# A change to a kernel

A Trainium2 kernel in raw Bass. Each change is traced through the code before it is run; then its result is given, and at the end why.

## The inputs

From the reference program:

~~~python
D_MODEL = 1024
BATCH = 1
SEQ = 256
DEPTH = 2
DEC_BATCH = 8
DEC_SEQ = 8
PAST_LEN = 1024
PAGE_SIZE = 128
HEAD_DIM = 64
ATTN_W = D_MODEL // 2
N_Q_HEADS = ATTN_W // HEAD_DIM
N_KV_HEADS = N_Q_HEADS // 4
Q_GROUP = N_Q_HEADS // N_KV_HEADS
KV_W = N_KV_HEADS * HEAD_DIM
WINDOW = 128
BLOCK = 128
ROT_DIM = HEAD_DIM // 4
ROPE_THETA = 500000.0
SSM_W = D_MODEL - ATTN_W
SSM_GROUP_CH = 16
N_SSM_GROUPS = SSM_W // SSM_GROUP_CH
SSM_STATE = 64
DT_MIN = 1e-3
DT_MAX = 1e-1
MIX_W = ATTN_W + SSM_W
IN_W = ATTN_W + 2 * KV_W + ATTN_W + 2 * SSM_W
SPLIT_IDX = (ATTN_W, ATTN_W + KV_W, ATTN_W + 2 * KV_W, 2 * ATTN_W + 2 * KV_W,
             2 * ATTN_W + 2 * KV_W + SSM_W)
EPS = 1e-6
NEG_INF = -1e30
kernel_name = "hymba_swa_sink_s5_adaln_step"
~~~

The reference program's inputs, by name, type and shape:

~~~text
x_prompt: float32 [1, 256, 1024]
x_sample: float32 [8, 8, 1024]
cache_k: float32 [2, 8, 128, 2, 64]
cache_v: float32 [2, 8, 128, 2, 64]
state_ssm_re: float32 [2, 8, 32, 64]
state_ssm_im: float32 [2, 8, 32, 64]
c_prompt: float32 [1, 1024]
c_sample: float32 [8, 1024]
norm_g: float32 [2, 1024]
w_ada: float32 [2, 1024, 3072]
b_ada: float32 [2, 3072]
w_in: float32 [2, 1024, 2304]
attn_sinks: float32 [2, 8]
ssm_a_re: float32 [2, 32, 64]
ssm_a_im: float32 [2, 32, 64]
ssm_log_dt: float32 [2, 32]
ssm_b_re: float32 [2, 32, 64, 16]
ssm_b_im: float32 [2, 32, 64, 16]
ssm_c_re: float32 [2, 32, 16, 64]
ssm_c_im: float32 [2, 32, 16, 64]
ssm_d: float32 [2, 32, 16]
w_glu: float32 [2, 512, 512]
b_glu: float32 [2, 512]
w_out: float32 [2, 1024, 1024]
final_g: float32 [1024]
~~~

## The kernel

This version passes the check below. Parts that the changes do not touch are left out, as marked.

~~~python
from contextlib import ExitStack
import numpy as np
import concourse.bass as bass
from concourse import mybir
from concourse.alu_op_type import AluOpType as ALU
F32 = mybir.dt.float32
F32R = mybir.dt.float32r
ACT = mybir.ActivationFunctionType
AX = mybir.AxisListType
P = 128
D = 1024
KT = D // P
DEPTH = 2
SEQ = 256
NB = 8
T = 8
NS = NB * T
TOK = SEQ + NS
J = TOK // T
JP = SEQ // T
PAD = 16
NPAIR = 2 * J + PAD
HD = 64
NQ = 4
KV = 2
# ... lines 26 to 28 left out
GC = 16
NST = 64
G = 2 * NI
MT = 4
# ... lines 33 to 35 left out
CT = 1 + NB
# ... lines 37 to 45 left out
C_ID, C_ROT, C_COS, C_SIN = 0, 128, 256, 576
# ... lines 47 to 52 left out
ADA_SS, ADA_GATE = (0, 2, 1, 3), (4, 5)
AROW = 32
DENSE = ([f"u{m}" for m in range(4)] + [f"q{m}" for m in range(4)] + ["k", "v"]
         + [f"za{m}" for m in range(4)] + [f"zs{m}" for m in range(4)]
         + ["glu0", "glu1"] + [f"out{m}" for m in range(8)])
# ... lines 58 to 68 stand in the diff
def chunk_units(x):
    return [f"ss{4 * x + n}" if x < 4 else f"gate{4 * x - 16 + n}" for n in range(4)]
def ring_order():
    return ([(0, f"ss{m}") for m in range(2, 16)]
            + [(l, unit) for l in range(DEPTH) for unit in DENSE if unit not in EARLY[l]])
# ... lines 74 to 82 left out
AM_JOBS = [(0, f"am{x}") for x in range(4)] + [(own, f"am{x}") for own, x in CHUNKS]
ADA_JOBS = AM_JOBS[:4] + [(0, "sinks")] + AM_JOBS[4:]
TURNED_AFTER = ({"u3": (0, 1, 2, 3), "q0": (4, 5), "q1": (6,), "q2": (7,)},
                {"rms": (0, 1, 2, 3), "u1": (4, 5), "q1": (6,), "q2": (7,)})
# ... lines 87 to 89 left out
def work_jobs():
    jobs = [(0, "cT")] + [(0, f"xT{k}") for k in range(4)] + [(0, "rowsT")] + [(0, f"xT{k}") for k in range(4, KT)]
    for l in range(DEPTH):
        ahead = l + 1 < DEPTH
        jobs += [(l, "rms"), (l, "rb")]
        if l == 0:
            jobs += [(0, f"at{x}") for x in range(4)] + [(0, f"CT{n}") for n in range(4)]
        jobs += [(l, x) for x in ("WB0", "WB1", "WB2", "WB3", "WB4", "WB5", "rope0", "WB6", "rope1", "WB7", "h0",
                                  "rope2")]
        if ahead:
            jobs.append((l + 1, "at0"))
        jobs += [(l, f"S{n}") for n in range(8)]
        jobs += [(l, x) for x in (("kcT0", "kcT1", "rope3", "rope4", "vT", "K0") if l == 0 else
                                  ("kcT0", "kcT1", "K0", "rope3", "rope4", "vT"))]
        if ahead:
            jobs.append((l + 1, "at1"))
        jobs += [(l, x) for x in ("ktok", "sc00", "sc01", *[f"y{n}" for n in range(4)],
# ... lines 107 to 113 stand in the diff
def constants():
    c = np.zeros((P, C_END), np.float32)
    c[:, C_ID:C_ID + P] = np.eye(P, dtype=np.float32)
    half = ROT // 2
    inv = (np.float32(500000.0) ** (-np.arange(half, dtype=np.float32) / np.float32(half))).astype(np.float32)
# ... lines 119 to 121 left out
    for kv in range(KV):
        a = kv * HD
# ... lines 124 to 132 left out
    for half_b in range(2):
        m = np.full((P, WIN + NS), NEG, np.float32)
# ... lines 135 to 141 left out
class Ring:
# ... lines 143 to 149 left out
    def bank(self, l, job):
        return self.banks[self._at(l, job)[0]]
    def room(self, l, job):
        b, k = self._at(l, job)
        return self._emptied[b], k
    def ready(self, l, job):
        b, k = self._at(l, job)
        return self._filled[b], k + 1
# ... lines 158 to 160 left out
    def filled(self, l, job):
        return self._filled[self._at(l, job)[0]]
    def emptied(self, l, job):
        return self._emptied[self._at(l, job)[0]]
# ... lines 165 to 187 left out
    if unit in EARLY[l]:
# ... lines 189 to 194 left out
    if unit in EARLY[l]:
        return sum(unit in EARLY[x] for x in range(l + 1))
    return UNITS.index((l, unit)) // RAW + 1
def build(nc, a, out):
    ctx = ExitStack()
    with ctx:
# ... lines 201 to 206 left out
        ident = const[:, C_ID:C_ID + P]
# ... lines 208 to 214 left out
        h_hi = sb("h_hi", [P, KT, TOK], F32R)
# ... lines 216 to 232 left out
        P0 = R1[:, 0:1024].rearrange("p (v i k) -> p v i k", v=KV, i=NQ)
        P1 = R1[:, 1024:3072].rearrange("p (v i k) -> p v i k", v=KV, i=NQ)
# ... lines 235 to 238 left out
        WB = R2[:, :].rearrange("p (n r i q) -> p n r i q", n=4, r=2, i=4)
        PT = R2[:, 0:3072].rearrange("p (n v q) -> p n v q", n=3, v=KV)
        PTc = R2[:, 3072:3584].rearrange("p (v b q) -> p v b q", v=KV, b=2)
        PTn = R2[:, 3584:4096].rearrange("p (v b q) -> p v b q", v=KV, b=2)
# ... lines 243 to 270 left out
        gs = sb("gs", [P, MT, TOK])
# ... lines 272 to 336 left out
        work = Ring(banks[3:8], [sem(f"work_filled{b}") for b in range(5)],
                    [sem(f"work_emptied{b}") for b in range(5)], work_jobs())
# ... lines 339 to 360 left out
        max_ready, p_exp, p_ready = sem("max_ready"), sem("p_exp"), sem("p_ready")
        mixhi, mix_ready = sem("mixhi"), sem("mix_ready")
        y1_ready, y_sq, y_arg, y_tanh = sem("y1_ready"), sem("y_sq"), sem("y_arg"), sem("y_tanh")
        yg_ready, yghi, yglo = sem("yg_ready"), sem("yghi"), sem("yglo")
# ... lines 365 to 368 left out
        def _(sp):
# ... lines 370 to 372 left out
            def load(l, unit):
# ... lines 374 to 377 left out
                tiles = dst.rearrange("p (k c) -> p k c", k=KT)
# ... lines 379 to 381 left out
                elif kind in ("q", "za"):
                    for kv in reversed(range(KV)):
                        c0 = (0 if kind == "q" else COL_ZA) + kv * NQ * HD + m * HD
                        src = a["w_in"][l, :, c0:c0 + HD].rearrange("(k p) c -> p k c", p=P)
# ... lines 386 to 390 left out
                elif kind == "glu":
                    src = a["w_glu"][l, :, m * 2 * P:(m + 1) * 2 * P].rearrange("(k p) c -> p k c", p=P)
                    sp.dma_start(dst.rearrange("p (k c) -> p k c", k=MT), src).then_inc(landed, 16)
                else:
                    for kv in range(KV):
                        r0 = kv * NQ * HD
                        src = a["w_out"][l, r0:r0 + NQ * HD, m * P:(m + 1) * P].rearrange("(k p) c -> p k c", p=HD)
                        sp.dma_start(tiles[kv * HD:(kv + 1) * HD, 0:MT, :], src).then_inc(landed, 16)
                    src = a["w_out"][l, MT * P:, m * P:(m + 1) * P].rearrange("(k p) c -> p k c", p=P)
                    sp.dma_start(tiles[:, MT:KT, :], src).then_inc(landed, 16)
            def caches(l):
# ... lines 402 to 405 left out
                for r, name in enumerate(("state_ssm_re", "state_ssm_im")):
                    src = a[name][own].rearrange("o b (i h) p -> (o b i) (h p)", h=2)
                    sp.dma_start(h0[:, r, :], src).then_inc(h0_in, 16)
# ... lines 409 to 419 left out
            def load_quad(l, n):
                _, own, x = QUADS[l][n]
                if (own, x) == (1, 0):
                    sp.wait_ge(*proj.ready(0, "BT1"))
                    sp.wait_ge(sinks_turned, 1)
                elif (own, x) == (1, 3):
                    sp.wait_ge(*work.ready(l, "PTn"))
                else:
                    sp.wait_ge(*work.ready(l, "S7"))
                for unit in chunk_units(x):
                    load(own, unit)
# ... lines 431 to 482 left out
            sp.dma_start(sel, a["constants"][0:NQ, C_SEL:C_END]).then_inc(sinks_in, 16)
            with nc.allow_non_contiguous_dma(reason="16 numbers"):
                sp.dma_start(sinkc, a["attn_sinks"].rearrange("l (v i) -> i (l v)", i=NQ)).then_inc(sinks_in, 16)
            for own, unit in UNITS[14:]:
                load(own, unit)
                l = own
                if unit == EARLY_AT and l + 1 < DEPTH:
                    sp.wait_ge(*work.ready(l, "ss1"))
                    sp.wait_ge(gated, (l + 1) * MT)
                    for early in EARLY[l + 1]:
# ... lines 493 to 503 stand in the diff
                    if SKEW_AT[l][s] == unit:
                        skew(l, s)
            sp.wait_ge(cache_copied, DEPTH * 32)
        @block.tensor
        def _(pe):
# ... lines 509 to 513 left out
            for k in range(KT):
                ins = nc.tensor.transpose(b[:, k * CT:(k + 1) * CT], cexp[:, k * P:(k + 1) * P], ident[0:CT, 0:CT])
            ins.then_inc(work.filled(0, "cT"), 1)
            pe.wait_ge(x_in, 32)
            for k in range(KT):
                if k == 4:
                    pe.wait_ge(small_in, 16 * 8)
                    pe.wait_ge(ldt_wide, 1)
                    pe.wait_ge(*work.room(0, "rowsT"))
                    b = work.bank(0, "rowsT")
                    nc.tensor.transpose(b[:, 0:R_END], rowsP, ident[0:R_END, 0:R_END])
                    nc.tensor.transpose(b[:, P:P + 3 * W], rowsS, ident[0:3 * W, 0:3 * W])\
                        .then_inc(work.filled(0, "rowsT"), 1)
                pe.wait_ge(*work.room(0, f"xT{k}"))
# ... lines 528 to 531 left out
                ins.then_inc(work.filled(0, f"xT{k}"), 1)
            def turn_inputs_B():
                pe.wait_ge(b_in, 16 * 2)
                for n in range(2):
                    b = proj.bank(0, f"BT{n}")
                    for c in range(8):
                        src = Braw[:, n * 8 + c:2048:GC]
                        ins = nc.tensor.transpose(b[:, c * 64:(c + 1) * 64], src, ident[0:64, 0:64])
                    ins.then_inc(proj.filled(0, f"BT{n}"), 1)
            def turn_inputs_C():
                pe.wait_ge(c_in, 16 * 4)
                for n in range(4):
                    pe.wait_ge(*work.room(0, f"CT{n}"))
# ... lines 545 to 548 left out
                    ins.then_inc(work.filled(0, f"CT{n}"), 1)
            def turn_sinks():
                b = ada.bank(0, "sinks")
                pe.wait_ge(sinks_in, 48)
                pe.wait_ge(*ada.room(0, "sinks"))
                mm(b[:, 0:DEPTH * KV], sel, sinkc, True, True).then_inc(sinks_turned, 1)
            def sum_squares(l, job, layers):
                pe.wait_ge(*work.room(l, job))
# ... lines 557 to 564 left out
                ins.then_inc(work.filled(l, job), 1)
            def spread_root(l):
                pe.wait_ge(rstd_done, l + 1)
                pe.wait_ge(*work.room(l, "rb"))
# ... lines 569 to 571 left out
                ins.then_inc(work.filled(l, "rb"), 1)
            def modulation(l, unit):
                kind, m = unit.rstrip("0123456789"), int(unit.lstrip("abcdefghijklmnopqrstuvwxyz"))
                x, n = (0 if kind == "ss" else 4) + m // 4, m % 4
                if n == 0:
                    pe.wait_ge(*ada.room(l, f"am{x}"))
                b = ada.bank(l, f"am{x}")
                src = place(l, unit)
# ... lines 580 to 585 left out
            def turn_modulation(l, x):
                pe.wait_ge(*ada.taken(l, f"am{x}"))
                pe.wait_ge(*work.room(l, f"at{x}"))
                for q in range(4):
                    ins = nc.tensor.transpose(work.bank(l, f"at{x}")[:, q * P:(q + 1) * P], arow_of(l, x)[:, q * P:(q + 1) * P],
                                              ident)
                ins.then_inc(work.filled(l, f"at{x}"), 1)
# ... lines 593 to 645 left out
            for l in range(DEPTH):
# ... lines 647 to 712 left out
                def kernels():
# ... lines 714 to 722 left out
                    ins.then_inc(work.filled(l, "K0"), 1)
# ... lines 724 to 737 left out
                pe.wait_ge(*work.room(l, "ktok"))
# ... lines 739 to 741 left out
                nc.tensor.transpose(b[0:NS, P:2 * P], kT[:, SEQ:TOK], ident).then_inc(work.filled(l, "ktok"), 1)
# ... lines 743 to 745 left out
                for kv in range(KV):
                    rows = slice(kv * HD, (kv + 1) * HD)
                    job = f"sc0{kv}"
                    pe.wait_ge(*work.room(l, job))
                    for i in range(NQ):
                        ins = mm(work.bank(l, job)[:, i * P:(i + 1) * P], qT[rows, i, 0:P], kT[rows, 0:P], True, True)
                    ins.then_inc(work.filled(l, job), 1)
                def carried(n):
                    pe.wait_ge(*work.room(l, f"y{n}"))
# ... lines 755 to 761 left out
                def local(n):
# ... lines 763 to 770 left out
                    ins.then_inc(work.filled(l, f"y{n}"), 1)
# ... lines 772 to 781 left out
                for kv in range(KV):
                    rows = slice(kv * HD, (kv + 1) * HD)
                    for n in range(2):
                        job = f"sc1{2 * kv + n}"
                        pe.wait_ge(*work.room(l, job))
# ... lines 787 to 789 left out
                        ins.then_inc(work.filled(l, job), 1)
                for kv in range(KV):
                    rows = slice(kv * HD, (kv + 1) * HD)
                    job = f"ss{kv}"
                    pe.wait_ge(*work.room(l, job))
                    pe.wait_ge(*work.taken(l, "kcT0"))
                    pe.wait_ge(*work.taken(l, "kcT1"))
                    for hb in range(2):
                        o = work.bank(l, job)[:, hb * (WIN + NS):(hb + 1) * (WIN + NS)]
# ... lines 799 to 804 left out
                    ins.then_inc(work.filled(l, job), 1)
                turn_modulation(l, 4)
                pe.wait_ge(*work.room(l, "state"))
                pe.wait_ge(fin_ready, l + 1)
                b = work.bank(l, "state")
                for r in range(2):
                    nc.tensor.transpose(b[:, r * P:(r + 1) * P],
                                        fin[:, r, 1:1 + NB, :].rearrange("p b i -> p (b i)"), ident)
                for r in range(2):
                    ins = nc.tensor.transpose(b[0:NI, (2 + r) * P:(3 + r) * P], fin[:, r, 0, :], ident)
                ins.then_inc(work.filled(l, "state"), 1)
# ... lines 816 to 835 stand in the diff
                    pe.wait_ge(*proj.room(l, f"glu{m}"))
                    for k in range(MT):
                        if m == 0:
                            pe.wait_ge(yglo, l * MT + k + 1)
                        c0 = k * 2 * P + (m % 2) * P
# ... lines 841 to 846 stand in the diff
                for kv in range(KV):
                    for hb in range(2):
                        x = kv * 2 + hb
                        ins = nc.tensor.transpose(work.bank(l, "PTc")[:, x * P:(x + 1) * P], Ps[:, kv, hb, 0:WIN], ident)
                ins.then_inc(work.filled(l, "PTc"), 1)
                for kv in range(KV):
                    for hb in range(2):
                        x = kv * 2 + hb
                        ins = nc.tensor.transpose(work.bank(l, "PTn")[0:NS, x * P:(x + 1) * P], Ps[:, kv, hb, WIN:], ident)
                ins.then_inc(work.filled(l, "PTn"), 1)
                for job, parts in (("pv0", ((0, 0),)), ("pv1", ((1, 0), (2, 1)))):
                    pe.wait_ge(*work.room(l, job))
                    for n, _ in parts:
                        for kv in range(KV):
                            pe.wait_ge(*work.taken(l, f"PT{2 * n + kv}"))
                    for kv in range(KV):
                        for x, (n, tile) in enumerate(parts):
                            ins = mm(work.bank(l, job)[kv * HD:(kv + 1) * HD, :], vtok[:, tile, kv * HD:(kv + 1) * HD],
                                     PT[:, n, kv, :], x == 0, x == len(parts) - 1)
                    ins.then_inc(work.filled(l, job), 1)
                pe.wait_ge(*work.room(l, "pvs"))
                pe.wait_ge(*work.taken(l, "PTc"))
                pe.wait_ge(*work.taken(l, "PTn"))
# ... lines 870 to 878 left out
                ins.then_inc(work.filled(l, "pvs"), 1)
                def project_out(m, tiles, first, last):
                    unit = f"out{m}"
                    if first:
                        pe.wait_ge(used_of(l, unit), uses_at(l, unit))
                        pe.wait_ge(*proj.room(l, unit))
                    for k in tiles:
                        if m == 0:
                            pe.wait_ge(mix_ready, l * 7 + (k - MT + 1 if k >= MT else 7))
                        ins = split_passes(proj.bank(l, unit)[:, 0:TOK], unit, k, slice(k * P, (k + 1) * P), k,
                                           first and k == tiles[0], last and k == tiles[-1])
                    if last:
                        ins.then_inc(proj.filled(l, unit), 1)
# ... lines 892 to 900 left out
            def outputs(half):
                for tile in range(3):
                    job, rows = f"yT{3 * half + tile}", P if tile < 2 else NS
                    ring = output_ring(3 * half + tile)
                    pe.wait_ge(*ring.room(DEPTH, job))
# ... lines 906 to 909 left out
                    ins.then_inc(ring.filled(DEPTH, job), 1)
# ... lines 911 to 914 left out
        def _(act):
# ... lines 916 to 919 left out
            act.dma_start(xin[0:NS, 2, :], a["x_sample"].rearrange("b t d -> (b t) d")).then_inc(x_in, 16)
            act.wait_ge(cond_in, 32)
            fn(cexp, crow, ACT.Tanh, scale=0.5).then_inc(silu_c, 1)
            def first_rows(tiles):
                for k in tiles:
                    act.wait_ge(*work.ready(0, f"xT{k}"))
                    fn(xT[:, k, :], work.bank(0, f"xT{k}")[:, 0:TOK], ACT.Copy).then_inc(work.emptied(0, f"xT{k}"), 1)
# ... lines 927 to 930 left out
            def inputs_B():
                for n in range(2):
                    act.wait_ge(*proj.ready(0, f"BT{n}"))
                    src = proj.bank(0, f"BT{n}")[:, :].rearrange("p (c w) -> p w c", c=8)
                    for r in range(2):
                        dst = Bsb[:, :, r, :, n * 8:(n + 1) * 8]
                        ins = fn(dst, src[:, r * W:(r + 1) * W, :].rearrange("p (l i) c -> p l i c", l=DEPTH), ACT.Copy)
                        if r == 1:
                            ins.then_inc(proj.emptied(0, f"BT{n}"), 1)
                        else:
                            step.add(ins)
            def inputs_C():
                for n in range(4):
                    l, r = n // 2, n % 2
                    act.wait_ge(*work.ready(0, f"CT{n}"))
                    for h in range(2):
                        rows = slice(h * NST, (h + 1) * NST)
                        src = work.bank(0, f"CT{n}")[rows, :].rearrange("p (i h c) -> p i h c", h=2, c=GC)[:, :, h, :]
# ... lines 949 to 963 left out
            def hi_part(l, n):
                unit = DENSE[n]
                act.wait_ge(loaded_of(l, unit), loads_at(l, unit))
                if n >= HL or l:
                    before, old = (l, DENSE[n - HL]) if n >= HL else (l - 1, DENSE[n - HL])
                    if old.startswith("glu"):
                        act.wait_ge(*proj.ready(before, f"glu{2 * int(old[3:]) + 1}"))
                    else:
                        act.wait_ge(*proj.ready(before, old))
                fn(w_hi[:, n % HL, :], place(l, unit), ACT.Copy).then_inc(hi_done, 1)
# ... lines 974 to 977 left out
            def modulation_rows(l, x):
# ... lines 979 to 981 left out
                if n:
                    before, job = AM_JOBS[n - 1]
# ... lines 984 to 988 left out
            for l in range(DEPTH):
# ... lines 990 to 997 left out
                def turned_B(n):
                    act.wait_ge(*work.ready(l, f"WB{n}"))
                    src = work.bank(l, f"WB{n}")[:, :].rearrange("p (i q) -> p i q", i=4)
# ... lines 1001 to 1050 left out
                for n in range(8):
                    job, r, q = f"S{n}", n % 2, n // 2
                    act.wait_ge(*work.ready(l, job))
                    for h in range(2):
                        rows = slice(h * NST, (h + 1) * NST)
                        src = work.bank(l, job)[rows, 0:4 * NPAIR].rearrange(
                            "p (i x) -> p i x", i=4)[:, :, h * J:(h + 1) * J]
                        ins = fn(Ssb[rows, r, 4 * q:4 * q + 4, :], src, ACT.Copy)
                        if h == 1:
                            ins.then_inc(work.emptied(l, job), 1)
                        else:
                            step.add(ins)
                for n in range(2):
                    act.wait_ge(*work.ready(l, f"kcT{n}"))
                    fn(kcT[:, 4 * n:4 * n + 4, :], work.bank(l, f"kcT{n}")[:, :].rearrange("p (b w) -> p b w", b=4),
                       ACT.Copy).then_inc(work.emptied(l, f"kcT{n}"), 1)
                def kernel_rows():
                        act.wait_ge(*work.ready(l, "K0"))
                        for q in range(4):
# ... lines 1070 to 1072 left out
                            if q == 3:
                                ins.then_inc(work.emptied(l, "K0"), 1)
# ... lines 1075 to 1085 left out
                fn(vtok[0:NS, 2, :], work.bank(l, "vT")[0:NS, 2 * P:3 * P], ACT.Copy).then_inc(work.emptied(l, "vT"), 1)
                def gate(n, job):
                    act.wait_ge(*proj.ready(l, job))
                    if n >= 2:
                        before = f"za{n - 2}" if n - 2 < 4 else f"zs{n - 6}"
                        act.wait_ge(*proj.taken(l, before))
                    fn(ez[:, n % 2, :], proj.bank(l, job)[:, 0:TOK], ACT.Tanh, scale=0.5).then_inc(gate_tanh, 1)
# ... lines 1093 to 1102 left out
                fn(ktok[0:NS, 1, :], work.bank(l, "ktok")[0:NS, P:2 * P], ACT.Copy).then_inc(work.emptied(l, "ktok"), 1)
                step.wait()
                act.wait_ge(*work.taken(l, "ktok"))
                for prompt, sample, src, new in ((out[2], out[6], ktok, 1), (out[3], out[7], vtok, 2)):
                    act.dma_start(prompt[own].rearrange("o b w v d -> (o b w) (v d)"), src[:, new - 1, :])\
                        .then_inc(kv_stored, 16)
                    act.dma_start(sample[own, :, WIN - T:WIN].rearrange("o b t v d -> (o b) t (v d)"),
                                  src[0:NS, new, :]).then_inc(kv_stored, 16)
# ... lines 1111 to 1115 left out
                def exponentials(g):
                    buf, n = ((P0, NQ), (P1, NQ), (Ps, 2))[g]
                    act.wait_ge(max_ready, l * 3 + g + 1)
                    for v in range(KV):
                        for i in range(n):
                            x = v * n + i
                            fn(buf[:, v, i, :], buf[:, v, i, :], ACT.Exp, scale=SCALE, bias=sm[:, g, 1, x:x + 1],
                               accum_out=sm[:, g, 2, x:x + 1])
                    fn(sm[:, g, 3, 0:KV * n], sm[:, g, 3, 0:KV * n], ACT.Exp).then_inc(p_exp, 1)
                exponentials(0)
                act.wait_ge(fin_ready, l + 1)
                for n in range(4):
                    act.wait_ge(*work.ready(l, f"y{n}"))
                    src = work.bank(l, f"y{n}")[:, 0:4 * NPAIR].rearrange("p (q x) -> p q x", q=4)[:, :, 0:2 * J]
                    fn(Ysb[:, 8 * n:8 * n + 8, :].rearrange("p (q h) j -> p q (h j)", h=2), src, ACT.Copy).then_inc(work.emptied(l, f"y{n}"), 1)
                def gelu_square(m):
                    act.wait_ge(y1_ready, l * MT + m + 1)
                    if m >= 2:
                        act.wait_ge(yg_ready, l * MT + m - 1)
                    fn(ge[:, m % 2, :], ycp[:, m, :], ACT.Square).then_inc(y_sq, 1)
                def gelu_tanh(m):
                    act.wait_ge(y_arg, l * MT + m + 1)
                    fn(ge[:, m % 2, :], ge[:, m % 2, :], ACT.Tanh, scale=GELU_A * GELU_B).then_inc(y_tanh, 1)
                def gelu_hi(m):
                    act.wait_ge(yg_ready, l * MT + m + 1)
                    fn(h_hi[:, MT + m, :], yg[:, m, :], ACT.Copy, scale=0.5).then_inc(yghi, 1)
                def turned_probabilities(n):
                    act.wait_ge(*work.ready(l, f"PT{n}"))
                    fn(PT[:, n // 2, n % 2, :], work.bank(l, f"PT{n}")[:, :], ACT.Copy)\
                        .then_inc(work.emptied(l, f"PT{n}"), 1)
                for n in range(4):
                    act.wait_ge(*work.taken(l, f"y{n}"))
# ... lines 1148 to 1159 stand in the diff
                fn(stage[0:NI, 2:4, :], work.bank(l, "state")[0:NI, 2 * P:4 * P].rearrange("p (r q) -> p r q", r=2),
                   ACT.Copy).then_inc(work.emptied(l, "state"), 1)
                step.wait()
                act.wait_ge(*work.taken(l, "state"))
                for r in range(2):
                    act.dma_start(out[8 + r][own].rearrange("o b (i h) p -> (o b i) (h p)", h=2), stage[:, r, :])\
# ... lines 1166 to 1195 stand in the diff
                        act.wait_ge(*proj.ready(l, f"glu{m}"))
                        if m < 2:
                            act.wait_ge(*proj.taken(l, f"zs{2 + m}"))
                        else:
# ... lines 1200 to 1214 stand in the diff
                hi_part(l, 21)
                for job, toks in (("pv0", slice(0, P)), ("pv1", slice(P, SEQ)), ("pvs", slice(SEQ, TOK))):
                    act.wait_ge(*work.taken(l, job))
                    fn(h_hi[:, 0:MT, toks], ga[:, :, toks], ACT.Copy, scale=0.5).then_inc(mixhi, 1)
                for m in range(8):
                    if m < 6:
                        hi_part(l, 22 + m)
                    elif m == 6 and l + 1 < DEPTH:
                        hi_part(l + 1, 0)
# ... lines 1224 to 1231 left out
                if l + 1 < DEPTH:
                    hi_part(l + 1, 1)
# ... lines 1234 to 1238 left out
            for half in range(2):
                cols = slice(half * 512, (half + 1) * 512)
                for tile in range(3):
                    n, rows = 3 * half + tile, P if tile < 2 else NS
                    if n % 2 == 0:
                        ring = output_ring(n)
                        act.wait_ge(*ring.ready(DEPTH, f"yT{n}"))
                        fn(ybuf[0:rows, tile, cols], ring.bank(DEPTH, f"yT{n}")[0:rows, :], ACT.Copy,
                           scale=rstd[0:rows, 0, tile:tile + 1]).then_inc(ring.emptied(DEPTH, f"yT{n}"), 1)
# ... lines 1248 to 1251 left out
                act.dma_start(out[1].rearrange("b t d -> (b t) d")[:, cols], ybuf[0:NS, 2, cols]).then_inc(y_stored, 16)
            act.wait_ge(y_stored, 64)
        @block.vector
        def _(dve):
# ... lines 1256 to 1272 left out
            ts(cT[:, :, 0:CT], work.bank(0, "cT")[:, 0:KT * CT].rearrange("p (k c) -> p k c", c=CT), 0.5, None, ALU.mult)\
                .then_inc(work.emptied(0, "cT"), 1)
            dve.wait_ge(*work.ready(0, "rowsT"))
            step.add(cp(rowsT[:, 0:R_END], work.bank(0, "rowsT")[:, 0:R_END]))
            cp(rowsT[:, P:P + 3 * W], work.bank(0, "rowsT")[:, P:P + 3 * W]).then_inc(work.emptied(0, "rowsT"), 1)
# ... lines 1278 to 1323 left out
            def lo_part(l, n):
                unit = DENSE[n]
                dve.wait_ge(hi_done, l * len(DENSE) + n + 1)
                tt(w_lo[:, n % HL, :], place(l, unit), w_hi[:, n % HL, :].bitcast(F32), ALU.subtract)\
                    .then_inc(used_of(l, unit), 1)
# ... lines 1329 to 1332 left out
            def modulation_of(l, x):
                c = (ADA_SS + ADA_GATE)[x]
                dst = mod[:, 4 * c:4 * c + 4, :]
                dve.wait_ge(*work.ready(l, f"at{x}"))
                src = work.bank(l, f"at{x}")[:, :].rearrange("p (q j c) -> p q c j", j=4, c=AROW)[:, :, 0:CT, :]
                v.tensor_reduce(dst, src, AX.X, ALU.add).then_inc(work.emptied(l, f"at{x}"), 1)
                dve.wait_ge(*work.taken(l, f"at{x}"))
                bias = small[:, l, S_BADA + 4 * c:S_BADA + 4 * c + 4].unsqueeze(2).to_broadcast([P, 4, CT])
                if c in (2, 3):
                    own(tt(dst, dst, bias, ALU.add))
                    g = small[:, l, S_G + 4 * (c - 2):S_G + 4 * (c - 1)].unsqueeze(2).to_broadcast([P, 4, CT])
                    stt(dst, dst, 1.0, g, ALU.add, ALU.mult).then_inc(mod_ready, 1)
                else:
                    tt(dst, dst, bias, ALU.add).then_inc(mod_ready, 1)
# ... lines 1347 to 1412 left out
            for l in range(DEPTH):
# ... lines 1414 to 1429 left out
                for pair in range(0, KT, 2):
# ... lines 1431 to 1440 left out
                    tiles = (pair, pair + 1)
# ... lines 1442 to 1514 left out
                def silu(n, job, dst):
                    dve.wait_ge(gate_tanh, l * 8 + n + 1)
                    stt(dst, ez[:, n % 2, :], 1.0, proj.bank(l, job)[:, 0:TOK], ALU.add, ALU.mult).then_inc(proj.emptied(l, job), 1)
# ... lines 1518 to 1557 left out
                def masked(job, dst, mask, n):
                    dve.wait_ge(*work.ready(l, job))
                    src = work.bank(l, job)[:, 0:n * dst.shape[2]].rearrange("p (i k) -> p i k", i=n)
                    tt(dst, src, mask, ALU.add).then_inc(work.emptied(l, job), 1)
# ... lines 1562 to 1574 left out
                def normalize(g):
                    buf, n = ((P0, NQ), (P1, NQ), (Ps, 2))[g]
                    x = KV * n
                    dve.wait_ge(p_exp, l * 3 + g + 1)
                    own(tt(sm[:, g, 2, 0:x], sm[:, g, 2, 0:x], sm[:, g, 3, 0:x], ALU.add))
                    own(v.reciprocal(sm[:, g, 4, 0:x], sm[:, g, 2, 0:x]))
                    r = sm[:, g, 4, 0:x].rearrange("p (v i) -> p v i", v=KV).unsqueeze(3)\
                        .to_broadcast([P, KV, n, buf.shape[3]])
                    tt(buf, buf, r, ALU.mult).then_inc(p_ready, 1)
# ... lines 1584 to 1587 left out
                for n in range(4):
                    masked(f"sc1{n}", P1[:, n // 2, 2 * (n % 2):2 * (n % 2) + 2],
                           const[:, C_MP:C_MP + 2 * P].unsqueeze(1).to_broadcast([P, 2, 2 * P]), 2)
                maximum(1)
                for kv in range(KV):
                    masked(f"ss{kv}", Ps[:, kv],
                           const[:, C_MS:C_MS + 2 * (WIN + NS)].rearrange("p (b k) -> p b k", b=2), 2)
# ... lines 1595 to 1601 left out
                    stt(yg[:, m, :], ge[:, m % 2, :], 1.0, ycp[:, m, :], ALU.add, ALU.mult).then_inc(yg_ready, 1)
                def gelu_lo(m):
                    dve.wait_ge(yghi, l * MT + m + 1)
                    stt(h_lo[:, MT + m, :], yg[:, m, :], 0.5, h_hi[:, MT + m, :].bitcast(F32), ALU.mult,
                        ALU.subtract).then_inc(yglo, 1)
# ... lines 1607 to 1616 stand in the diff
                    stt(ycp[:, m, :], u_sb[:, m].rearrange("p t j -> p (t j)"), cur[:, S_D + m:S_D + m + 1],
                        ycp[:, m, :], ALU.mult, ALU.add).then_inc(y1_ready, 1)
# ... lines 1619 to 1642 stand in the diff
                        dve.wait_ge(*proj.taken(l, f"glu{m}"))
                        own(stt(e, e, 1.0, yg[:, m, :], ALU.add, ALU.mult))
                        dst = gs[:, m, :].rearrange("p (j t) -> p t j", t=T)
                        tt(dst, dst, e.rearrange("p (t j) -> p t j", t=T), ALU.mult).then_inc(gated, 1)
                    if pair[0] == 0:
                        lo_part(l, 20)
                for m in range(MT):
                    dve.wait_ge(mixhi, l * 7 + 1 + m)
                    stt(h_lo[:, MT + m, :], gs[:, m, :], 0.125, h_hi[:, MT + m, :].bitcast(F32), ALU.mult, ALU.subtract)\
                        .then_inc(mix_ready, 1)
                heads = (("pv0", slice(0, P)), ("pv1", slice(P, SEQ)), ("pvs", slice(SEQ, TOK)))
                for job, toks in heads:
                    dve.wait_ge(*work.ready(l, job))
                    if job != "pvs":
                        tt(ga[:, :, toks], work.bank(l, job)[:, :].rearrange("p (i q) -> p i q", i=NQ), ga[:, :, toks],
                           ALU.mult).then_inc(work.emptied(l, job), 1)
                    else:
                        g4 = ga[:, :, toks].rearrange("p i (b t) -> p i b t", b=NB)
                        tt(g4, work.bank(l, job)[:, 0:NS * NQ].rearrange("p (b i t) -> p i b t", b=NB, i=NQ), g4,
                           ALU.mult).then_inc(work.emptied(l, job), 1)
                lo_part(l, 21)
                for n, (job, toks) in enumerate(heads):
                    dve.wait_ge(*work.taken(l, job))
                    dve.wait_ge(mixhi, l * 7 + 4 + n + 1)
                    stt(h_lo[:, 0:MT, toks], ga[:, :, toks], 0.5, h_hi[:, 0:MT, toks].bitcast(F32), ALU.mult,
                        ALU.subtract).then_inc(mix_ready, 1)
                dve.wait_ge(mod_ready, 9 if l == 0 else 12)
                for m in range(8):
# ... lines 1671 to 1677 left out
                    tt(rt[:, 0, 0:NS].rearrange("p (b t) -> p b t", b=NB), samples(b[:, 0:TOK]),
                       per_sample(2 * KT + m), ALU.mult).then_inc(proj.emptied(l, job), 1)
                    dve.wait_ge(*proj.taken(l, job))
                    tt(xT[:, m, SEQ:TOK], xT[:, m, SEQ:TOK], rt[:, 0, 0:NS], ALU.add).then_inc(x_ready, 1)
# ... lines 1682 to 1694 left out
            for n in (1, 3, 5):
# ... lines 1696 to 1698 left out
                ts(ybuf[0:rows, tile, half * 512:(half + 1) * 512], ring.bank(DEPTH, f"yT{n}")[0:rows, :],
                   rstd[0:rows, 0, tile:tile + 1], None, ALU.mult).then_inc(ring.emptied(DEPTH, f"yT{n}"), 1)
        @block.gpsimd
        def _(pool):
# ... lines 1703 to 1724 left out
            def prepare(l, before):
# ... lines 1726 to 1753 left out
                if before is not None:
                    pool.wait_ge(*work.ready(before, "y3"))
# ... lines 1756 to 1758 left out
                for i0 in range(0, NI, 2):
# ... lines 1760 to 1762 left out
                    for r in range(2):
# ... lines 1764 to 1770 left out
                        ins = tt(Gm[:, r, i0:i0 + 2], t[0], t[1], ALU.subtract if r else ALU.add)
                        if (i0, r) == (NI - 2, 1):
                            ins.then_inc(g_ready, 1)
                            pool.wait_ge(g_ready, l + 1)
# ... lines 1775 to 1781 stand in the diff
                step.restart()
                prepare(before + 1, before)
            for k in range(KT):
                pool.wait_ge(x_ready, (DEPTH - 1) * KT + k + 1)
# ... lines 1786 to 1789 left out
OUTS = [(1, SEQ, D), (NB, T, D), (DEPTH, 1, WIN, KV, HD), (DEPTH, 1, WIN, KV, HD), (DEPTH, 1, G, NST),
        (DEPTH, 1, G, NST), (DEPTH, NB, WIN, KV, HD), (DEPTH, NB, WIN, KV, HD), (DEPTH, NB, G, NST),
# ... lines 1792 to 1804 left out
~~~

## The check

Each version is built for the chip and then run in the instruction-level simulator with its race detector on. The run must end, and the outputs must be finite and agree with the reference within bounds. A version can fail by a data race, a semaphore race, a deadlock, NaN or inf, wrong values, a read of memory that it has not written, or a refusal by the build. The simulator fills memory that was never written with NaN and refuses most reads of bytes that still belong to an earlier tile.

## Change 1, to the kernel above

~~~diff
--- before.py
+++ after.py
@@ -58,11 +58,11 @@
 RAW = 4
 QUADS = ((("q1", 1, 0), ("za0", 1, 1), ("za2", 0, 4), ("zs0", 1, 2), ("zs3", 0, 5), ("out3", 1, 3)),
          (("za2", 1, 4), ("zs3", 1, 5)))
-QUAD_LOADS = ({"q1": 0, "za2": 1, "zs1": 2, "zs3": 3, "glu1": 4, "out5": 5}, {"za2": 0, "glu1": 1})
+QUAD_LOADS = ({"q1": 0, "za2": 1, "zs0": 2, "zs3": 3, "glu1": 4, "out5": 5}, {"za0": 0, "glu1": 1})
 EARLY = (["ss0", "ss1", "u0", "u1"], ["u2", "u3", "u0", "u1"])
 EARLY_AT = "out3"
 CACHES_AT = "q1"
-SKEW_AT = (["zs0", "zs0", "zs0", "zs0", "zs1", "zs1", "zs1", "zs1"],
+SKEW_AT = (["zs1"] * T,
            ["za1", "za1", "za2", "za2", "za3", "za3", "zs0", "zs0"])
 GATES_AT = (8, 12)
 HL = 2
@@ -107,7 +107,7 @@
                                   "sc10", "sc11", "sc12", "sc13", "ss0", "ss1", "at4", "state")]
         if ahead:
             jobs.append((l + 1, "at2"))
-        jobs += [(l, x) for x in ("PT0", "PT1", "at5", "PT2", "PT3", "PT4", "PT5", "PTc", "PTn", "pv0", "pv1", "pvs")]
+        jobs += [(l, x) for x in ("PT0", "PT1", "PT2", "PT3", "at5", "PT4", "PT5", "PTc", "PTn", "pv0", "pv1", "pvs")]
         if ahead:
             jobs.append((l + 1, "at3"))
     return jobs + [(DEPTH, job) for job in LAST_JOBS]
@@ -493,11 +493,11 @@
                         load(l + 1, early)
                 if unit == "k":
                     u_turns(l)
+                if unit in QUAD_LOADS[l]:
+                    load_quad(l, QUAD_LOADS[l][unit])
                 if unit == "zs3":
                     y_turns(l)
                     cached_values(l)
-                if unit in QUAD_LOADS[l]:
-                    load_quad(l, QUAD_LOADS[l][unit])
                 if unit == CACHES_AT:
                     caches(l)
                 for s in range(T):
@@ -816,20 +816,19 @@
                 pe.wait_ge(*work.taken(l, "vT"))
                 for m in range(4):
                     project(l, f"zs{m}")
-                    if m == 3 and l + 1 < DEPTH:
+                    if m == 2 and l + 1 < DEPTH:
                         turn_modulation(l + 1, 2)
                     modulations(l, f"zs{m}")
-                pe.wait_ge(p_ready, l * 3 + 1)
-                for n in range(6):
-                    if n == 2:
-                        turn_modulation(l, 5)
-                        pe.wait_ge(p_ready, l * 3 + 2)
-                    job, kv = f"PT{n}", n % 2
-                    pe.wait_ge(*work.room(l, job))
-                    for i in range(NQ):
-                        src = P0[:, kv, i, :] if n < 2 else P1[:, kv, i, (n // 2 - 1) * P:(n // 2) * P]
-                        ins = nc.tensor.transpose(work.bank(l, job)[:, i * P:(i + 1) * P], src, ident)
-                    ins.then_inc(work.filled(l, job), 1)
+                def turn_probabilities(tiles):
+                    for n in tiles:
+                        pe.wait_ge(p_ready, l * 3 + (1 if n < 2 else 2))
+                        job, kv = f"PT{n}", n % 2
+                        pe.wait_ge(*work.room(l, job))
+                        for i in range(NQ):
+                            src = P0[:, kv, i, :] if n < 2 else P1[:, kv, i, (n // 2 - 1) * P:(n // 2) * P]
+                            ins = nc.tensor.transpose(work.bank(l, job)[:, i * P:(i + 1) * P], src, ident)
+                        ins.then_inc(work.filled(l, job), 1)
+                turn_probabilities(range(4))
                 for m in range(4):
                     unit = f"glu{m // 2}"
                     pe.wait_ge(used_of(l, unit), uses_at(l, unit))
@@ -841,6 +840,8 @@
                         ins = split_passes(proj.bank(l, f"glu{m}")[:, 0:TOK], unit, k, slice(c0, c0 + P), MT + k,
                                            k == 0, k == MT - 1)
                     ins.then_inc(proj.filled(l, f"glu{m}"), 1)
+                turn_modulation(l, 5)
+                turn_probabilities(range(4, 6))
                 pe.wait_ge(p_ready, l * 3 + 3)
                 pe.wait_ge(*work.room(l, "PTc"))
                 pe.wait_ge(*work.room(l, "PTn"))
@@ -1148,12 +1149,6 @@
                 for t in range(0, T, 2):
                     act.dma_start(y_dram[:, :, t, :].rearrange("g c j -> c g j"), Ysb[t * GC:(t + 1) * GC])\
                         .then_inc(y_out, 16)
-                exponentials(1)
-                gate(4, "zs0")
-                hi_part(l, 16)
-                exponentials(2)
-                gate(5, "zs1")
-                hi_part(l, 17)
                 act.wait_ge(*work.ready(l, "at4"))
                 act.wait_ge(*work.ready(l, "state"))
                 step.add(fn(stage[:, 0:2, :], work.bank(l, "state")[:, 0:2 * P].rearrange("p (r q) -> p r q", r=2), ACT.Copy))
@@ -1166,30 +1161,34 @@
                         .then_inc(state_stored, 16)
                     act.dma_start(out[4 + r][own].rearrange("o b (i h) p -> (o b i) (h p)", h=2), stage[0:NI, 2 + r, :])\
                         .then_inc(state_stored, 16)
-                gelu_square(0)
-                gelu_square(1)
-                gate(6, "zs2")
-                hi_part(l, 18)
-                gelu_tanh(0)
-                gelu_tanh(1)
+                exponentials(1)
+                gate(4, "zs0")
+                hi_part(l, 16)
                 if l + 1 < DEPTH:
                     act.wait_ge(state_stored, (l + 1) * 64)
                     modulation_rows(l + 1, 2)
+                gelu_square(0)
+                gelu_square(1)
+                exponentials(2)
+                gate(5, "zs1")
+                hi_part(l, 17)
+                gelu_tanh(0)
+                gelu_tanh(1)
                 gelu_square(2)
                 gelu_square(3)
-                gate(7, "zs3")
+                gate(6, "zs2")
+                hi_part(l, 18)
                 gelu_hi(0)
                 gelu_hi(1)
+                gelu_tanh(2)
+                gelu_tanh(3)
+                gate(7, "zs3")
+                gelu_hi(2)
+                gelu_hi(3)
                 act.wait_ge(state_stored, (l + 1) * 64)
                 modulation_rows(l, 5)
-                for n in range(2):
-                    turned_probabilities(n)
-                gelu_tanh(2)
-                gelu_tanh(3)
-                gelu_hi(2)
-                gelu_hi(3)
                 hi_part(l, 19)
-                for n in range(2, 6):
+                for n in range(4):
                     turned_probabilities(n)
                 for pair in ((0, 1), (2, 3)):
                     for m in pair:
@@ -1200,15 +1199,16 @@
                             act.wait_ge(gated, l * MT + m - 1)
                         fn(ez[:, m % 2, :], proj.bank(l, f"glu{m}")[:, 0:TOK], ACT.Tanh, scale=0.5,
                            bias=hbglu[:, l, m:m + 1]).then_inc(proj.emptied(l, f"glu{m}"), 1)
-                    if pair[0] == 2:
-                        act.wait_ge(*work.ready(l, "PTc"))
-                        fn(PTc, work.bank(l, "PTc")[:, :].rearrange("p (v b q) -> p v b q", v=KV, b=2), ACT.Copy)\
-                            .then_inc(work.emptied(l, "PTc"), 1)
-                        act.wait_ge(*work.ready(l, "PTn"))
-                        fn(PTn[0:NS], work.bank(l, "PTn")[0:NS, :].rearrange("p (v b q) -> p v b q", v=KV, b=2), ACT.Copy)\
-                            .then_inc(work.emptied(l, "PTn"), 1)
                     if pair[0] == 0:
                         hi_part(l, 20)
+                for n in range(4, 6):
+                    turned_probabilities(n)
+                act.wait_ge(*work.ready(l, "PTc"))
+                fn(PTc, work.bank(l, "PTc")[:, :].rearrange("p (v b q) -> p v b q", v=KV, b=2), ACT.Copy)\
+                    .then_inc(work.emptied(l, "PTc"), 1)
+                act.wait_ge(*work.ready(l, "PTn"))
+                fn(PTn[0:NS], work.bank(l, "PTn")[0:NS, :].rearrange("p (v b q) -> p v b q", v=KV, b=2), ACT.Copy)\
+                    .then_inc(work.emptied(l, "PTn"), 1)
                 for m in range(MT):
                     act.wait_ge(gated, l * MT + m + 1)
                     fn(h_hi[:, MT + m, :], gs[:, m, :], ACT.Copy, scale=0.125).then_inc(mixhi, 1)
@@ -1607,10 +1607,6 @@
                 silu(4, "zs0", gs[:, 0, :])
                 lo_part(l, 16)
                 modulation_of(l, 4)
-                normalize(0)
-                silu(5, "zs1", gs[:, 1, :])
-                lo_part(l, 17)
-                normalize(1)
                 dve.wait_ge(y_back, (l + 1) * 64)
                 dve.wait_ge(kv_stored, (l + 1) * 64)
                 for m in range(MT):
@@ -1619,24 +1615,28 @@
                 dve.wait_ge(y1_ready, (l + 1) * MT)
                 gelu_argument(0)
                 gelu_argument(1)
-                silu(6, "zs2", gs[:, 2, :])
-                lo_part(l, 18)
+                normalize(0)
+                silu(5, "zs1", gs[:, 1, :])
+                lo_part(l, 17)
                 gelu_product(0)
                 gelu_product(1)
                 gelu_argument(2)
                 gelu_argument(3)
-                silu(7, "zs3", gs[:, 3, :])
+                normalize(1)
+                silu(6, "zs2", gs[:, 2, :])
+                lo_part(l, 18)
+                if l + 1 < DEPTH:
+                    modulation_of(l + 1, 2)
                 gelu_lo(0)
                 gelu_lo(1)
                 gelu_product(2)
                 gelu_product(3)
+                silu(7, "zs3", gs[:, 3, :])
                 gelu_lo(2)
                 gelu_lo(3)
                 lo_part(l, 19)
-                if l + 1 < DEPTH:
-                    modulation_of(l + 1, 2)
+                normalize(2)
                 modulation_of(l, 5)
-                normalize(2)
                 for pair in ((0, 1), (2, 3)):
                     for m in pair:
                         e = ez[:, m % 2, :]
@@ -1775,7 +1775,7 @@
                         else:
                             own(ins)
                 if before is not None:
-                    pool.wait_ge(*work.ready(before, "pvs"))
+                    pool.wait_ge(mix_ready, (before + 1) * 7)
                     all_turned()
             prepare(0, None)
             for before in range(DEPTH - 1):
~~~

### Trace

1. Hunks in order.
 - Constants: layer 0's quad 2 loads at "zs0", not "zs1"; layer 1's quad 0 at "za0", not "za2"; all layer 0 skews at "zs1".
 - Work ring: at5 moves from between PT1 and PT2 to between PT3 and PT4.
 - SP: `load_quad` moves before `y_turns` and `cached_values`.
 - PE: `turn_modulation(l + 1, 2)` at m == 2; PT0..PT3 before glu; at5, PT4, PT5 after.
 - ACT: state copies ahead of `exponentials(1)`; gates, squares, tanhs and `gelu_hi` reordered against zs jobs; PT4, PT5, PTc, PTn copied after the glu tanhs.
 - DVE: normalize, silu, the gelu steps and `modulation_of` reordered.
 - Pool: waits `mix_ready` for (before+1)*7, not pvs ready.

2. Work ring, five banks, assuming round robin from the list (the body of `Ring` is left out). Layer 0 from sc10 = 0: sc10..sc13 0-3, ss0 4, ss1 5, at4 6, state 7, at2' 8, PT0..PT3 9-12, at5 13, PT4 14, PT5 15, PTc 16, PTn 17, pv0 18, pv1 19, pvs 20. PE issues at4, state, at2', PT0..PT3, glu, at5, PT4, PT5, PTc, PTn, which is this order. State needs sc12 emptied, which DVE's `masked` does before silu(4). PT2 needs at4 (DVE), and PT3 needs state (ACT). At5 needs at2' emptied, done after `lo_part(l, 18)` and before any glu wait. PT4 needs PT0 taken; ACT turns 0..3 before its glu waits. pv0 needs at5, emptied after `normalize(2)`. Layer 1 lacks at2': PT0 is 8 and at5 is 12, behind state at 7. No cycle in either layer.

3. Could ACT's earlier state wait deadlock? It needs PE's `state`, which waits `fin_ready` (already awaited by ACT above) and sc12. Neither needs `exponentials(1)` or gate(4), so this closes.

4. Quad (1,2) is used at zs0: PE `modulations(0, "zs0")` waits for loads that SP issues after unit zs3. That unit follows its slot's user four places earlier, za3 (n = 13), whose `lo_part` precedes silu(4) and n = 16. ACT's `modulation_rows(l + 1, 2)` then follows `hi_part(l, 16)`, which waits zs0 ready. PE's turn at m == 2 waits for those rows. PE has finished zs0's modulations by then, so no wait points backwards. The destinations and inner waits of `load` are left out; the printed S7 wait remains. Layer 1's quad at za0 waits S7, a job listed among the q ropes, and h0's `caches` load went out at q1. Nothing printed makes S7 need za1.

5. p_ready: PE's PT0..PT3 wait l*3+1, then l*3+2. DVE runs `normalize(0)` before silu(5) and `normalize(1)` before silu(6), with `exponentials(1)` and `exponentials(0)` ahead on ACT. PT4 and PT5 wait 2 again, PTc 3, with `normalize(2)` after `lo_part(l, 19)`. Values climb in order, so the counts fit.

6. The gelu scratch `ge[:, m % 2, :]`: square(2) waits `yg_ready` l*MT+1, and DVE's product(0) precedes argument(2). On ACT the chain is sq0, sq1, exp2, gate5, hi17, tanh0, tanh1, sq2, sq3; on DVE arg0, arg1, norm0, silu5, lo17, prod0, prod1, arg2. Each wait's producer is reached, and no slot is reused early.

7. The ez slots: gate(6) waits zs0 taken and gate(7) waits zs1 taken, both inside `gate`. Glu 0 and 1 wait zs2 and zs3 taken. These waits moved with their calls.

8. Next the target of `gelu_hi`: `fn(h_hi[:, MT + m, :], yg[:, m, :], ACT.Copy, scale=0.5)`, behind only `act.wait_ge(yg_ready, l * MT + m + 1)`. `h_hi` is `[P, KT, TOK]`, so m = 0 and 1 overwrite tiles 4 and 5. Who still reads these tiles? The zs weights come from w_in as `(k p) c -> p k c` with KT = 8 tiles, so a zs projection contracts all eight tiles of the normalized input. The body of `project` is left out. The printed glu and out calls of `split_passes` pass an activation-tile index (MT + k, k) that matches what ACT puts into `h_hi`, so the same hi/lo pair feeds the projections.

9. What ordered the write behind zs3 before? The old ACT stream had `gate(7, "zs3")` immediately before `gelu_hi(0)`, and `gate` begins `act.wait_ge(*proj.ready(l, job))`. So PE had completed zs3, the last reader of normalized h, before tile 4 changed. The new stream reads `gate(6, "zs2")`, `hi_part(l, 18)`, `gelu_hi(0)`, `gelu_hi(1)`, `gelu_tanh(2)`, `gelu_tanh(3)`, `gate(7, "zs3")`. The removed order is zs3's.

10. Does another wait supply it? `hi_part(l, 18)`: n = 18 is glu0, n - HL = 16 is zs2, so it waits zs2 ready only. `yg_ready` 1 comes from DVE's product(0), which follows silu(5) (zs1) and `lo_part(l, 17)`. That last subtracts zs3's weights, an input of the projection and not its completion. `modulation_rows(l + 1, 2)` needs PE at zs0 only. The ACT waits before `gelu_hi(0)` therefore reach PE no further than zs2's completion. PE meanwhile starts zs3 after zs2, held only by the early-ready at2' turn. Nothing holds ACT back from tile 4 while zs3 streams k = 0..7.

11. DVE has the same hole. `gelu_lo(0)` and `gelu_lo(1)` write `h_lo[:, 4]` and `h_lo[:, 5]` behind `yghi` l*MT+1 and +2, after silu(6) and before silu(7). silu(7) alone, through gate_tanh 8, would imply zs3 ready. So both halves of tiles 4 and 5 can change under PE's reads. In contrast, `gelu_hi(2)` comes after gate(7) and is ordered; `gelu_lo(2)` follows silu(7).

12. Is the overlap real in time? After zs2, ACT runs a 320-column tanh and a 1024-column copy. By the Trainium skill's ScalarE page an ACTIVATE costs about 0.2 to 0.3 us plus 0.83 ns per element, so roughly 1.6 us. Zs3 needs several matmul passes over eight tiles of 320 columns, comparable or longer. Overlap is plausible, and the missing order is itself what the race detector looks for.

13. Remaining places. PT copies into R2 still follow `modulation_rows(l, 5)`. PTc and PTn copies come after glu's tanhs, and glu does not need them. The Pool wait on `mix_ready` (before+1)*7 needs 4 + 3 increments, of which DVE gives the last three after pvs.

14. Weighing: no cycle or miscount was found. The fault met first is in layer 0: ACT's write of `h_hi` tile 4, then DVE's of `h_lo`, unordered against PE's zs3 reads. Wrong values could follow, but the unordered access should be reported first. The forecast is a data race. Remaining doubt rests on the unprinted body of `project`.

Verdict before the run: it fails with a data race (chance of passing: 5 in 100).

### Result

The version failed with a data race.

~~~text
RaceCondition: Single-core race (core 0)
WRITE(h_hi) without proper synchronization with prior op READ(h_hi) which is PE instruction #929, but this WRITE is only synchronized with PE instructions through #910.
Prior Instruction I-1556 :  PE Matmult out=[dt.float32@bank1_set:[[512, 128], [1, 320]]] in=[dt.float32r@h_hi_set+1280:[[2560, 128], [1, 320]], dt.float32r@w_lo_set+1536:[[2048, 128], [1, 128]]] start_tensor_calc=False stop_tensor_calc=False tile_size=(128, 128) tile_position=(0, 0) 
Current Instruction I-3714 : ACT Activation wait:S[yg_ready]>=1 out=[dt.float32r@h_hi_set+1280:[[2560, 128], [1, 320]]] in=[dt.float32@R3_set+1280:[[2560, 128], [1, 320]], 0, 0.5, 0] func=ActivationFunctionType.Copy  update:S[yghi]++1
~~~

## Trying a fix

Steps 8 to 11 found it. PE #929 is a zs3 matmul: `h_hi_set+1280` is tile 4, float32r `[P, 320]`, and `w_lo_set+1536` likely its weights. I-3714 is `gelu_hi(0)`, behind `yg_ready>=1`, synchronized only through #910. `gate(7, "zs3")` must precede it, which orders `gelu_lo` too.

~~~diff
--- before.py
+++ after.py
@@ -1179,9 +1179,9 @@
                 gate(6, "zs2")
                 hi_part(l, 18)
+                gate(7, "zs3")
                 gelu_hi(0)
                 gelu_hi(1)
                 gelu_tanh(2)
                 gelu_tanh(3)
-                gate(7, "zs3")
                 gelu_hi(2)
                 gelu_hi(3)
~~~

`gate(7, "zs3")` waits for zs3's completion before any `gelu_hi`, and `yghi` carries that order to `gelu_lo(0)` and `gelu_lo(1)`. Its other wait, zs1 taken, is met by silu(5), and zs3's weights need only `hi_part(l, 17)` and `lo_part(l, 17)`, both earlier, so no cycle appears. All counts stay. The risk is a second race hidden behind this one, in moved loads, skews or scratch whose lines are left out. Chance of passing: 82 in 100.

The patched version passed the check.

The run confirms that placing `gate(7, "zs3")` first closes the race and ends without a deadlock; the patched version was not run on a chip. The patch cures the fault. It gives up the overlap of `gelu_hi(0)`, `gelu_hi(1)` and, without need, `gelu_tanh(2)` and `gelu_tanh(3)` with zs3. That PE #929 belongs to zs3 is an inference, since `project` is left out, but the message supports it: `w_lo_set+1536` is slot 1, tile 4, a slot that `n % HL` gives to zs1 and zs3, and ACT had already waited for zs2 in `hi_part(l, 18)`.

## Why change 1 failed

The rule, from code and message: a write in place must be ordered after the last PE read of that tile. Before the change `act.wait_ge(*proj.ready(l, job))`, inside `gate(7, "zs3")`, protected both `gelu_hi` and, through `yghi`, `gelu_lo`. The Trainium skill's architecture page calls unsynchronised access by independent engines a real hazard, so a chip could compute zs3 from overwritten activations; not run.

The trace in hindsight. Steps 8 to 10 decided it: tiles 4 and 5, the removed `gate(7, "zs3")` order, and zs2 as the last PE completion known.

Step 10 is false in "held only by the early-ready at2' turn": zs3 also needs its low weights, written by `lo_part(l, 17)`, and PE does read `w_lo`. The conclusion stands.

Step 8 inferred the source of the zs weights and `project` from left-out lines; the run settles that PE reads tile 4 of `h_hi`. Step 2 assumed a round-robin ring. Step 4 did not trace the moved load of chunk (0, 4); the patched version keeps that move and passes. Step 11's DVE half was never reported. The patched version leaves the `gelu_lo` calls where they were and orders them through `yghi`.

To carry over. When an in-place write is moved ahead of an unrelated-looking call on its queue, check whether that call's wait was the proof that the last PE reader of the overwritten tile had finished, and do the same for the paired hi and lo writes.
